# A change to a kernel

A Trainium2 kernel in raw Bass. Each change is traced through the code before it is run; then its result is given, and at the end why.

## The inputs

From the reference program:

~~~python
D_MODEL = 1024
BATCH = 1
SEQ = 256
DEPTH = 2
CONV_CH = D_MODEL // 2
CONV_WIDTH = 31
NSA_HEADS = 8
NSA_KV_HEADS = 2
HEAD_DIM = (D_MODEL // 2) // NSA_HEADS
CMP_BLOCK = 32
CMP_STRIDE = 16
CMP_HIDDEN = 256
SEL_BLOCK = 64
SEL_TOP_N = 16
WINDOW = 512
Q_BLOCK = 128
FORCE_SCORE = 1e4
SHORT_CONV_WIDTH = 3
MEM_LEN = 256
XA_HEADS = 4
XA_HEAD_DIM = D_MODEL // XA_HEADS
N_GROUPS = 4
EXPERTS_PER_GROUP = 8
N_EXPERTS = N_GROUPS * EXPERTS_PER_GROUP
EXPERT_HIDDEN = D_MODEL // 2
EXPERT_TOP_K = 2
DISPATCH_ROWS = 256
DN_ALPHA = (2 * DEPTH) ** 0.25
DN_BETA = (8 * DEPTH) ** -0.25
LN_EPS = 1e-5
NEG_INF = -1e30
KV_COLS = NSA_KV_HEADS * HEAD_DIM
EVEN_SPLIT_SIZES = (CONV_CH, CONV_CH, NSA_HEADS * HEAD_DIM, KV_COLS, KV_COLS, KV_COLS, KV_COLS, KV_COLS, KV_COLS, 3 * NSA_HEADS)
EVEN_IN_COLS = sum(EVEN_SPLIT_SIZES)
kernel_name = 'hybrid_conformer_nsa_shortconv_hmoe'
~~~

The reference program's inputs, by name, type and shape:

~~~text
x: float32 [1, 256, 1024]
mem: float32 [1, 256, 1024]
mem_wk: float32 [1024, 1024]
mem_wv: float32 [1024, 1024]
ev_w_in: float32 [1, 1024, 2328]
ev_conv_w: float32 [1, 31, 512]
ev_conv_b: float32 [1, 512]
ev_cnorm_g: float32 [1, 512]
ev_cnorm_b: float32 [1, 512]
ev_cmp_pe_k: float32 [1, 32, 64]
ev_cmp_w1_k: float32 [1, 2048, 256]
ev_cmp_w2_k: float32 [1, 256, 64]
ev_cmp_pe_v: float32 [1, 32, 64]
ev_cmp_w1_v: float32 [1, 2048, 256]
ev_cmp_w2_v: float32 [1, 256, 64]
ev_w_out: float32 [1, 1024, 1024]
od_w_in: float32 [1, 1024, 3072]
od_conv_w: float32 [1, 3, 1024]
od_w_out: float32 [1, 1024, 1024]
ln_mix_g: float32 [2, 1024]
ln_mix_b: float32 [2, 1024]
xa_wq: float32 [2, 1024, 1024]
xa_wo: float32 [2, 1024, 1024]
ln_xa_g: float32 [2, 1024]
ln_xa_b: float32 [2, 1024]
moe_wg: float32 [2, 1024, 4]
moe_bg: float32 [2, 4]
moe_we: float32 [2, 1024, 4, 8]
moe_be: float32 [2, 4, 8]
moe_w1: float32 [2, 32, 1024, 512]
moe_w3: float32 [2, 32, 1024, 512]
moe_w2: float32 [2, 32, 512, 1024]
ln_ffn_g: float32 [2, 1024]
ln_ffn_b: float32 [2, 1024]
~~~

## The kernel

This version passes the check below. Parts that the changes do not touch are left out, as marked.

~~~python
import math
from contextlib import ExitStack
import concourse.bass as bass
from concourse import mybir
F32 = mybir.dt.float32
BF16 = mybir.dt.bfloat16
U32 = mybir.dt.uint32
I32 = mybir.dt.int32
ACT = mybir.ActivationFunctionType
ALU = mybir.AluOpType
AX = mybir.AxisListType.X
P = 128
D = 1024
S = 256
TT = S // P
KC = D // P
DEPTH = 2
# ... lines 18 to 26 left out
NG = 4
EPG = 8
NE = NG * EPG
CAP = 32
Q = 4
# ... lines 32 to 39 left out
ALPHA = (2 * DEPTH) ** 0.25
# ... lines 41 to 46 left out
class Steps:
    def __init__(self, eng, sem):
        self.eng, self.sem, self.n = eng, sem, 0
    def mark(self, ins):
        ins.then_inc(self.sem, 1)
        self.n += 1
        return self.n
    def wait(self, n=None):
        self.eng.wait_ge(self.sem, self.n if n is None else n)
    def do(self, ins):
        self.mark(ins)
        self.wait()
def program(nc, T, out):
    ctx = ExitStack()
    with ctx:
        def sb(name, shape, dt=F32):
            return ctx.enter_context(nc.sbuf_tensor(name, shape, dt))
        def sem(name):
            return ctx.enter_context(nc.semaphore(name))
# ... lines 66 to 80 left out
        xT = sb("xT", [P, KC, S])
# ... lines 82 to 98 left out
        scr = sb("scr", [P, 2, S])
# ... lines 100 to 102 left out
        ones = sb("ones", [P, P])
# ... lines 104 to 110 left out
        half = sb("half", [P, TT])
        iota = sb("iota", [P, S + 1])
        eps = sb("eps", [P, 1])
        round_caps = sb("round_caps", [P, ROUNDS])
        u = sb("u", [P, S])
        rows1, rows2 = u[:, 0:P], u[0:C_ALL, P:2 * P]
        cw = sb("cw", [P, TAPS * CC])
        cols = sb("cols", [P, C_ALL])
# ... lines 119 to 124 stand in the diff
        topi = sb("topi", [P, TT, 2, 8], U32)
        topf = sb("topf", [P, TT, 2, 8])
        other = sb("other", [P, TT, NG])
        e01 = sb("e01", [P, TT, 2, NE])
        rs = sb("rs", [P, 8, TT])
        mask = sb("mask", [P, TT, NE])
        place = sb("place", [P, TT, NE])
        gate = sb("gate", [P, TT, NE])
        beyond = sb("beyond", [NE, ROUNDS])
        units_of = sb("units_of", [NE, 1])
        units = sb("units", [1, DEPTH, 2, NE + 1], I32)
        def carve(t, shapes):
            flat = t[:].rearrange({3: "p a b -> p (a b)", 4: "p a b c -> p (a b c)", 5: "p a b c d -> p (a b c d)"}[len(t.shape)])
            at, found = 0, []
            for names, sizes in shapes:
# ... lines 140 to 142 left out
                v_ = flat[:, at:at + n]
# ... lines 144 to 148 left out
        xgT, hid, hidT, th, glu, y, comb, disp, dispg = carve(xT, [
# ... lines 150 to 156 left out
        bn = sb("bn", [P, TT, Q, 6])
        mv = sb("mv", [P, TT, 2])
        rstd = sb("rstd", [P, TT, 1])
# ... lines 160 to 162 left out
        banks = [ctx.enter_context(nc.psum_tensor(f"bank{i}", [P, 512], F32)) for i in range(8)]
# ... lines 164 to 174 left out
        small_loaded = sem("small_loaded")
        bias_loaded = sem("bias_loaded")
# ... lines 177 to 203 left out
        ln_rstd = sem("ln_rstd")
        n_ready = sem("n_ready")
# ... lines 206 to 210 left out
        x_ready = [sem(f"x_ready{t}") for t in range(TT)]
        xT_by_dve = sem("xT_by_dve")
        xT_by_act = sem("xT_by_act")
        gexp_in = sem("gexp_in")
        gexp = sem("gexp")
        eexp_in = sem("eexp_in")
# ... lines 217 to 222 stand in the diff
        units_ready = sem("units_ready")
        class Family:
            def __init__(self, name):
                self.hid_done = sem(f"{name}_hid_done")
                self.tanh_done = sem(f"{name}_tanh_done")
# ... lines 228 to 239 left out
        families = [Family(f"moe{L}") for L in range(DEPTH)]
        slot_of, slot_uses, slot_last = {}, [0] * SLOTS, [None] * SLOTS
        order = []
        bank_of, fills, rotation = {}, [0] * 8, [0]
# ... lines 244 to 246 left out
        def slot(key):
            return slot_ap(slot_of[key][0])
        def wait_loaded(eng, key):
            s, n = slot_of[key]
            eng.wait_ge(loaded[s], 16 * n)
        def claim(pe, key, bank=None):
            b = rotation[0] if bank is None else bank
            if bank is None:
                rotation[0] = (b + 1) % 8
            if fills[b]:
                pe.wait_ge(bank_drained[b], fills[b])
            fills[b] += 1
            bank_of[key] = (b, fills[b])
            return banks[b]
        def filled(ins, key):
            ins.then_inc(bank_filled[bank_of[key][0]], 1)
        def wait_filled(eng, key):
            b, n = bank_of[key]
            eng.wait_ge(bank_filled[b], n)
            return banks[b]
        def drained(ins, key):
            ins.then_inc(bank_drained[bank_of[key][0]], 1)
        def wait_drained(eng, key):
            b, n = bank_of[key]
            eng.wait_ge(bank_drained[b], n)
# ... lines 272 to 278 left out
        def _(sp):
# ... lines 280 to 331 left out
            for L in range(DEPTH):
# ... lines 333 to 380 left out
                for e in range((TURNS - 2) * SETS, NE - SETS):
                    next_expert(e, e % SETS)
                for e in range(NE - SETS, NE):
# ... lines 384 to 387 left out
                at[0] = slots[(NE - SETS) % SETS][0]
            for t in range(TT):
                for done, h in enumerate((1, 0)):
                    hh = slice(512 * h, 512 * (h + 1))
# ... lines 392 to 395 left out
        def _(pe):
            mm = nc.tensor.matmul
            used = [0]
            def release(ins, key):
                assert order[used[0]] == key, (order[used[0]], key)
                used[0] += 1
                ins.then_inc(weights_used, 1)
            def keep_warm(ps, n):
# ... lines 404 to 415 stand in the diff
                    if h == 0:
                        keep_warm(ps, warm)
                        if key[0] == "n":
                            normal(key[1], t)
                    if key[0] == "x":
                        pe.wait_ge(x_loaded[t], 16)
                    for k in range(4):
                        cols_ = src[:, t, :].rearrange("p (q k) -> p k q", k=KC)[:, 4 * h + k, :]
                        ins = nc.tensor.transpose(ps[:, k * P:(k + 1) * P], cols_, ident[:, :])
                    filled(ins, (key, t, h))
            def transposed(key, src):
                for t in range(TT):
                    turned(key, src, t)
            AS_TURNED = [k for c in range(4) for k in (4 + c, c)]
            def fresh_part(i, k, t):
                c, h = k % 4, k // 4
                if c < 3:
                    pe.wait_ge((xT_by_act, xT_by_dve)[h], 3 * (TT * i + t) + c + 1)
                else:
                    wait_drained(pe, (("n", i), t, h))
            def wait_xT(key):
                for t in range(TT):
                    for h in range(2):
                        wait_drained(pe, (key, t, h))
            def by_weight(fresh, wkey, c0, rhs, ps, last):
                w = slot(wkey)[:, 0:KC * last].rearrange("p (k n) -> p k n", k=KC)
                for k in AS_TURNED:
                    if fresh is not None:
                        for t in range(TT):
# ... lines 445 to 451 stand in the diff
                    ws.append(slot(f"{name}{'ab'[h]}").rearrange("p (k n) -> p k n", k=KC))
                for t in range(TT):
                    for h in range(2):
                        ps = claim(pe, ("f", i, t, h))
                        for k in range(KC):
                            ins = mm(ps[:, :], oT[:, k, t * P:(t + 1) * P], ws[h][:, k, :], start=(k == 0), stop=(k == KC - 1))
# ... lines 458 to 463 stand in the diff
            def signal_release(key, tile):
                b, n = bank_of[tile]
                pe.wait_ge(bank_filled[b], n)
                release(pe.nop(), key)
            pe.wait_ge(zero_ready, 1)
# ... lines 469 to 471 left out
            for c in range(CC):
                ps = claim(pe, ("a", c))
                if c == 0:
                    keep_warm(ps, 4)
# ... lines 476 to 478 left out
                by_weight(None, "av", c * P, xT, ps[:, 0:S], 512)
            wait_loaded(pe, "ag")
            for c in range(CC):
                filled(by_weight(None, "ag", c * P, xT, banks[bank_of[("a", c)][0]][:, S:2 * S], 512), ("a", c))
# ... lines 483 to 485 left out
            ps = claim(pe, ("cols",))
            nc.tensor.transpose(ps[:, 0:TAPS * CC], rows1[0:TAPS * CC, :], ident[0:TAPS * CC, 0:TAPS * CC])
            filled(nc.tensor.transpose(ps[:, 128:128 + C_ALL], rows2[0:C_ALL, :], ident[0:C_ALL, 0:C_ALL]), ("cols",))
# ... lines 489 to 624 left out
            pe.wait_ge(small_loaded, 16 * 12)
# ... lines 626 to 641 left out
            for r in range(2):
                ps = claim(pe, ("sc", r))
                rr = slice(r * HD, (r + 1) * HD)
                for t in range(TT):
                    for c in range(CC):
                        ins = mm(ps[:, (t * CC + c) * 16:(t * CC + c) * 16 + NCMP], qT[rr, c, t * P:(t + 1) * P],
                                 k_cmpT[rr, c // 2, 0:NCMP], start=True, stop=True)
                filled(ins, ("sc", r))
# ... lines 650 to 654 left out
            signal_release("mv1", ("mv", 1, 1))
# ... lines 656 to 661 left out
                if c > 0:
                    weigh(c - 1)
                attend(c)
            weigh(CC - 1)
            rotation[0] = 0
# ... lines 667 to 672 stand in the diff
                        for part in "chb":
                            wait_loaded(pe, f"od_{part}{h}")
                        for c in range(4):
                            ps = claim(pe, ("odc", 4 * h + c))
                            by_weight(2 if h == 0 and c == 0 else None, f"od_c{h}", c * P, xT, ps[:, 0:S], 512)
                            filled(by_weight(None, f"od_h{h}", c * P, xT, ps[:, S:2 * S], 512), ("odc", 4 * h + c))
                            ps = claim(pe, ("odb", 4 * h + c))
                            filled(by_weight(None, f"od_b{h}", c * P, xT, ps[:, 0:S], 512), ("odb", 4 * h + c))
                        signal_release(f"od_c{h}", ("odb", 4 * h + 3))
                        release(pe.nop(), f"od_h{h}")
# ... lines 683 to 689 stand in the diff
                    if j % 2 == 0:
                        wait_loaded(pe, wkey)
                    ps = claim(pe, ("xq", L, j))
                    for c in range(2):
                        ins = by_weight(3 * L if j + c == 0 else None, wkey, ((2 * j + c) % 4) * P, xT, ps[:, c * S:(c + 1) * S], 512)
                    filled(ins, ("xq", L, j))
                    if j % 2:
                        signal_release(wkey, ("xq", L, j))
                def xscores(h):
                    wait_drained(pe, ("xq", L, h))
                    ps = claim(pe, ("xs", L, h))
                    for t in range(TT):
                        for c in range(2):
                            ins = mm(ps[:, t * S:(t + 1) * S], qxT[:, 2 * h + c, t * P:(t + 1) * P],
                                     mem_kT[:, 2 * h + c, :], start=(c == 0), stop=(c == 1))
                    filled(ins, ("xs", L, h))
                def xattend(h):
                    pe.wait_ge(prob_ready, 2 * CC + L * XH + h + 1)
                    ps = claim(pe, ("xp", L, h))
# ... lines 709 to 712 left out
                    filled(ins, ("xp", L, h))
                def xweigh(h):
                    wait_drained(pe, ("xp", L, h))
                    ps = claim(pe, ("xo", L, h))
                    for c in range(2):
                        for m in range(2):
                            ins = mm(ps[:, c * S:(c + 1) * S], mem_v[:, m, (2 * h + c) * P:(2 * h + c + 1) * P],
                                     probT[:, h % 2, 0, m, :], start=(m == 0), stop=(m == 1))
                    filled(ins, ("xo", L, h))
                xqueries(0)
                xqueries(1)
                if L == 0:
                    for j in range(4):
                        wait_drained(pe, ("mk", j))
                        wait_drained(pe, ("mv", j % 2, j // 2))
# ... lines 728 to 740 left out
                xweigh(1)
                xattend(3)
                xweigh(2)
                xweigh(3)
                for h in range(XH):
# ... lines 746 to 761 stand in the diff
                    mm(acc[q][:, t * n:(t + 1) * n], residual[:, :], x[:, t, q * n:(q + 1) * n],
                       start=False, stop=False, skip_group_check=True)
                for q in range(Q):
                    mm(acc[q][:, :], zero16[:, 0:P], zero16[:, :], start=True, stop=False, skip_group_check=True)
                pe.wait_ge(x_ready[0], 3 * L + 2)
# ... lines 767 to 769 left out
                ps = claim(pe, ("pos", L))
                pe.wait_ge(bank_drained[7], fills[7])
                pe.wait_ge(mask_ready, TT * (L + 1))
                mm(ps[:, 0:NE], tri[:, :], mask[:, 0, :], start=True, stop=True)
                mm(ps[:, NE:2 * NE], tri[:, :], mask[:, 1, :], start=True, stop=False)
                filled(mm(ps[:, NE:2 * NE], ones[:, :], mask[:, 0, :], start=False, stop=True), ("pos", L))
                bX, b1, _, bY = banks[4:8]
                for t in range(TT):
                    ins = mm(bY[0:NE, 0:ROUNDS], mask[:, t, :], ones[:, 0:ROUNDS], start=(t == 0), stop=(t == TT - 1))
                ins.then_inc(counted, 1)
                pe.wait_ge(x_ready[1], 3 * L + 2)
# ... lines 781 to 785 left out
                qs = [slice(q * CAP, (q + 1) * CAP) for q in range(Q)]
# ... lines 787 to 825 left out
                mm(bY[0:1, 64 + NE:64 + 2 * NE], units_of[:, :], tri[0:NE, 0:NE], start=True, stop=True).then_inc(first_ready, 1)
# ... lines 827 to 874 left out
                for q in range(Q):
                    filled(mm(acc[q][:, 0:8], zero16[:, 0:P], zero16[:, 0:8], start=False, stop=True, skip_group_check=True),
                           ("f", 3 * L + 2, q))
                if L + 1 < DEPTH:
                    turned(("n", 3 * L + 2), x, 0, 14)
                    turned(("n", 3 * L + 2), x, 1, 4)
        def gain(st, v, i, t):
            v.wait_ge(gb_loaded, 32 * (i + 1))
            for h in range(2):
                wait_filled(v, (("n", i), t, h))
            return st.mark(nc.vector.tensor_tensor(x[:, t, :], x[:, t, :], gb[:, 0, :], ALU.mult))
        def gain_bias(st, v, i, t, multiplied=None):
            st.wait(gain(st, v, i, t) if multiplied is None else multiplied)
            nc.vector.tensor_tensor(x[:, t, :], x[:, t, :], gb[:, 1, :], ALU.add).then_inc(x_ready[t], 1)
        def row_rstd(v, i, t, groups):
            nc.vector.bn_aggr(out=mv[:, t, :], in_=bn[:, t, 0:groups, :].rearrange("p a b -> p (a b)")).then_inc(ln_stats, 1)
        def to_xT(st, v, i, t):
            ps = wait_filled(v, (("n", i), t, 1))
            for k in range(4, KC):
                ins = nc.vector.tensor_scalar(xT[:, k, t * P:(t + 1) * P], ps[:, (k - 4) * P:(k - 3) * P],
                                              lngT[:, i, 0, k:k + 1], lngT[:, i, 1, k:k + 1], ALU.mult, ALU.add)
# ... lines 896 to 938 stand in the diff
            return 2 * Q if i == LAST else Q + Q // 2
        def moe_norm_dve(st, v, i):
            L, n = i // 3, D // Q
            def stats(t, qs):
                for q in qs:
                    ps = wait_filled(v, ("f", i, q))
                    nc.vector.bn_stats(out=bn[:, t, q, :], in_=ps[:, t * n:(t + 1) * n]).then_inc(bank_stats, 1)
            def moments(t):
                v.wait_ge(bank_stats, 2 * Q * L + Q * (t + 1))
                row_rstd(v, i, t, Q)
            def shifts(t):
                v.wait_ge(ln_rstd, 2 * i + t + 1)
                nc.vector.scalar_tensor_tensor(out=shift[:, t, :], in0=mv[:, t, 0:1], scalar=-1.0, in1=rstd[:, t, :],
                                               op0=ALU.mult, op1=ALU.mult).then_inc(row_scale[t], 1)
            stats(0, range(Q))
            moments(0)
            stats(1, MOE_ORDER[:2])
            shifts(0)
            stats(1, MOE_ORDER[2:])
            moments(1)
            if i < LAST:
# ... lines 960 to 962 left out
                for q in range(2):
                    ps = banks[bank_of[("f", i, q)][0]]
# ... lines 965 to 967 left out
                    v.sem_inc(bank_drained[bank_of[("f", i, q)][0]], 1)
# ... lines 969 to 972 left out
            else:
                v.wait_ge(gb_loaded, 32 * (i + 1))
                for t in range(TT):
                    for done, h in enumerate((1, 0)):
                        hh = slice(512 * h, 512 * (h + 1))
                        v.wait_ge(act_plain[t], (Q, Q // 2)[t] * L + 2 * (done + 1))
                        st.do(nc.vector.tensor_tensor(x[:, t, hh], x[:, t, hh], gb[:, 0, hh], ALU.mult))
                        nc.vector.tensor_tensor(x[:, t, hh], x[:, t, hh], gb[:, 1, hh], ALU.add).then_inc(out_ready, 1)
                        if t + done == 0:
                            shifts(1)
        def moe_norm_act(a, i):
            L, n = i // 3, D // Q
            for t in range(TT):
                a.wait_ge(row_scale[t], L + 1)
                for done, q in enumerate(MOE_ORDER):
                    if t == 1 and i < LAST and q < 2:
                        continue
# ... lines 990 to 992 left out
                    ins = nc.scalar.activation(x[:, t, q * n:(q + 1) * n], ps[:, t * n:(t + 1) * n], ACT.Identity,
                                               scale=rstd[:, t, :], bias=shift[:, t, :])
                    ins.then_inc(act_plain[t], 1)
            if i < LAST:
                a.wait_ge(act_plain[1], Q // 2 * (L + 1))
                for q in (2, 3):
                    a.sem_inc(bank_drained[bank_of[("f", i, q)][0]], 1)
# ... lines 1000 to 1005 stand in the diff
                    if k < 3:
                        ins.then_inc(xT_by_act, 1)
                drained(ins, (("n", i), t, 0))
        @block.vector
        def _(v):
            st = Steps(v, dve_step)
            tt, ts, stt, cp = nc.vector.tensor_tensor, nc.vector.tensor_scalar, nc.vector.scalar_tensor_tensor, nc.vector.tensor_copy
# ... lines 1013 to 1015 left out
            nc.vector.memset(g8[:, :, :], NEG)
            st.do(nc.vector.memset(pc[:, :, :, :], 0.0))
            zeros_set = st.n
            for t in range(TT):
                for h in range(2):
                    if h:
                        ps = wait_filled(v, (("x",), t, h))
                        drained(cp(xT[:, 4 * h:4 * h + 4, t * P:(t + 1) * P], ps[:, :].rearrange("p (k s) -> p k s", k=4)), (("x",), t, h))
            for c in range(CC):
                v.wait_ge(sig_ready, c + 1)
                ps = banks[bank_of[("a", c)][0]]
                drained(stt(out=aT[:, c, PAD:PAD + S], in0=scr[:, c % 2, :], scalar=1.0, in1=ps[:, 0:S], op0=ALU.add, op1=ALU.mult), ("a", c))
            ps = wait_filled(v, ("cols",))
            ts(cw[:, 0:TAPS * CC], ps[:, 0:TAPS * CC], 0.5, None, ALU.mult)
            drained(cp(cols[:, :], ps[:, P:P + C_ALL]), ("cols",))
            wait_drained(v, ("cols",))
            for t in range(TT):
                ps = wait_filled(v, (("mem",), t, 1))
                drained(cp(memT[:, 4:8, t * P:(t + 1) * P], ps[:, :].rearrange("p (k s) -> p k s", k=4)), (("mem",), t, 1))
# ... lines 1035 to 1044 left out
            for k in range(TAPS):
                for c in range(CC):
# ... lines 1047 to 1051 left out
                    st.wait(base + (k - 1) * CC + c + 1)
# ... lines 1053 to 1067 left out
            drained(ins, ("cmean",))
            wait_drained(v, ("cmean",))
            for c in range(CC):
                tt(aT[:, c, PAD:PAD + S], oT[:, c, :], oT[:, c, :], ALU.mult).then_inc(sq_ready, 1)
# ... lines 1072 to 1075 left out
            st.wait()
            for c in range(CC):
                ts(oT[:, c, :], oT[:, c, :], cols[:, C_CG + c:C_CG + c + 1], cols[:, C_CN + c:C_CN + c + 1],
                   ALU.mult, ALU.add).then_inc(convn_ready, 1)
# ... lines 1080 to 1082 left out
            st.wait()
            for c in range(CC):
                ts(oT[:, c, :], oT[:, c, :], 0.5, None, ALU.mult).then_inc(a_out, 1)
# ... lines 1086 to 1091 left out
            drained(tt(gt, gt, hh, ALU.mult), ("ch",))
            v.wait_ge(gelu_tanh, 1)
            stt(out=hh, in0=gt, scalar=1.0, in1=hh, op0=ALU.add, op1=ALU.mult).then_inc(gelu_out, 1)
# ... lines 1095 to 1097 left out
            st.wait(zeros_set)
            v.wait_ge(consts_ready, 2)
            gv = gates[:, :, :].rearrange("p t (h b) -> p t h b", b=3)
            for r in range(2):
# ... lines 1102 to 1108 left out
                drained(ins, ("sc", r))
# ... lines 1110 to 1130 left out
            def soft_in(c):
                o = 32 + 16 * (c % 2)
                ps = wait_filled(v, ("s", c, 0))
                nc.vector.tensor_reduce(stat[:, o:o + 4], ps[:, :].rearrange("p (n k) -> p n k", n=4), AX, ALU.max, negate=True).then_inc(neg_max, 1)
                for r in range(2):
                    ps = wait_filled(v, ("s", c, 1 + r))
                    nc.vector.tensor_reduce(stat[:, o + 8 + 2 * r:o + 10 + 2 * r], ps[:, :].rearrange("p (b k) -> p b k", b=2),
                                            AX, ALU.max, negate=True).then_inc(neg_max, 1)
            def soft_out(c, t):
# ... lines 1140 to 1149 left out
                st.do(tt(s2, s2, gv[:, t, 2 * c:2 * c + 2, 1:3], ALU.mult))
                pv = weights[c % 2][:, :, t, 0:2 * n].rearrange("p r (b k) -> p r b k", b=2)
                tt(pv, pv, s2.unsqueeze(3).to_broadcast([P, 2, 2, n]), ALU.mult).then_inc(prob_ready, 1)
            def evac_pU(c):
                ps = wait_filled(v, ("pT", c, 2))
                drained(cp(probT[:, 0, :, :, P:S], ps[:, :].rearrange("p (b k q) -> p b k q", b=2, k=2)), ("pT", c, 2))
            soft_in(0)
            for c in range(CC):
                soft_out(c, 0)
                soft_out(c, 1)
# ... lines 1160 to 1165 stand in the diff
                    for c in range(KC):
                        pch = wait_filled(v, ("odc", c))
                        v.wait_ge(od_c, c + 1)
                        ub = aT[:, c % 2, PAD - 2:PAD + S]
                        st.do(tt(aT[:, c % 2, PAD:PAD + S], scr[:, c % 2, :], pch[:, S:2 * S], ALU.mult))
                        w = [cols[:, C_OD + 8 * k + c:C_OD + 8 * k + c + 1] for k in range(3)]
                        drained(ts(u[:, :], ub[:, 2:2 + S], w[2], None, ALU.mult), ("odc", c))
                        wait_drained(v, ("odc", c))
                        for k in (1, 0):
# ... lines 1175 to 1181 stand in the diff
                    nc.vector.tensor_reduce(stat[:, o:o + 2], ps[:, :].rearrange("p (t k) -> p t k", t=2), AX, ALU.max, negate=True).then_inc(neg_max, 1)
                def x_out(h):
                    o = 32 + 8 * (h % 2)
                    wait_drained(v, ("xs", L, h))
                    s2 = stat[:, o + 2:o + 4]
                    st.do(nc.vector.reciprocal(s2, s2))
                    pv = prob[:, h % 2, :, 0:S]
                    tt(pv, pv, s2.unsqueeze(2).to_broadcast([P, 2, S]), ALU.mult).then_inc(prob_ready, 1)
                x_in(0)
                for h in range(XH):
                    x_out(h)
                    if h + 1 < XH:
                        x_in(h + 1)
                    ps = wait_filled(v, ("xp", L, h))
# ... lines 1196 to 1213 stand in the diff
                    st.do(nc.vector.max(top[:, t, 1, :], every))
                    st.do(nc.vector.max_index(topi[:, t, 1, :], top[:, t, 1, :], every))
                def two_experts(t):
                    st.do(cp(topf[:, t, 1, 0:2], topi[:, t, 1, 0:2]))
# ... lines 1218 to 1234 stand in the diff
                def column(t_, e):
                    return t_[:, :, bass.ds(e, 1)] if not isinstance(e, int) else t_[:, :, e:e + 1]
                def build(e, r):
                    at_ = slice(1, 1 + CAP) if isinstance(r, int) else bass.ds(r * CAP + 1, CAP)
                    tt(disp, iota[:, at_].unsqueeze(1).to_broadcast([P, TT, CAP]),
                       column(place, e).to_broadcast([P, TT, CAP]), ALU.is_equal).then_inc(fam.disp_built, 1)
                def weight(e):
                    tt(dispg, disp.unsqueeze(2).to_broadcast([P, TT, Q, CAP]),
                       column(gate, e).unsqueeze(3).to_broadcast([P, TT, Q, CAP]), ALU.mult).then_inc(fam.disp_gated, 1)
                def take(fam, xg):
                    nc.vector.transpose(xg, banks[4][:, 0:S].rearrange("p (q k) -> p k q", k=KC)).then_inc(fam.gathered, 1)
                def silu_in(fam):
                    stt(out=glu, in0=th, scalar=1.0, in1=banks[5][0:P // 2, 0:S], op0=ALU.add, op1=ALU.mult).then_inc(fam.glu_done, 1)
                def glu_out(fam):
                    for a in range(2):
                        ins = stt(out=hid[a * 64:(a + 1) * 64, :], in0=glu[:, a * P:(a + 1) * P], scalar=0.5,
                                  in1=banks[5][P // 2:P, a * P:(a + 1) * P], op0=ALU.mult, op1=ALU.mult)
# ... lines 1252 to 1264 left out
                drained(stt(out=place[:, :, :], in0=pv, scalar=1.0, in1=mask[:, :, :], op0=ALU.add, op1=ALU.mult), ("pos", L))
# ... lines 1266 to 1269 left out
                nc.vector.tensor_reduce(units_of[:, :], beyond[:, :], AX, ALU.add).then_inc(units_of_ready, 1)
# ... lines 1271 to 1276 left out
                cp(units[0:1, L, :, 0:NE], banks[7][0:1, 64:64 + 2 * NE].rearrange("p (f e) -> p f e", f=2)).then_inc(units_ready, 1)
# ... lines 1278 to 1285 left out
                st.wait()
# ... lines 1287 to 1308 left out
                v.sem_inc(fam.disp_built, 1)
# ... lines 1310 to 1313 left out
        def _(a):
            st = Steps(a, act_step)
            act, cp = nc.scalar.activation, nc.scalar.copy
            for t in range(TT):
                ps = wait_filled(a, (("x",), t, 0))
                drained(cp(xT[:, 0:4, t * P:(t + 1) * P], ps[:, :].rearrange("p (k s) -> p k s", k=4)), (("x",), t, 0))
            for c in range(CC):
# ... lines 1321 to 1323 left out
                act(scr[:, c % 2, :], ps[:, S:2 * S], ACT.Tanh, scale=0.5).then_inc(sig_ready, 1)
            for t in range(TT):
                ps = wait_filled(a, (("mem",), t, 0))
                drained(cp(memT[:, 0:4, t * P:(t + 1) * P], ps[:, :].rearrange("p (k s) -> p k s", k=4)), (("mem",), t, 0))
# ... lines 1328 to 1330 left out
            for j in range(2):
                ps = wait_filled(a, ("q", j))
                drained(nc.scalar.mul(qT[:, 2 * j:2 * j + 2, :], ps[:, :].rearrange("p (c s) -> p c s", c=2), HD ** -0.5), ("q", j))
# ... lines 1334 to 1341 left out
            a.sem_inc(bank_drained[bank_of[("z",)][0]], 1)
# ... lines 1343 to 1345 left out
            drained(ins, ("k",))
            for t in range(TT):
# ... lines 1348 to 1350 left out
                drained(ins, ("v", t))
            for j in range(4):
                ps = wait_filled(a, ("mk", j))
                drained(nc.scalar.mul(mem_kT[:, 2 * j:2 * j + 2, :], ps[:, :].rearrange("p (c s) -> p c s", c=2), (D // XH) ** -0.5), ("mk", j))
            ps = wait_filled(a, ("cvar",))
            drained(act(scr[:, 0, :], ps[:, 0:S], ACT.Sqrt, bias=eps[:, :]), ("cvar",))
# ... lines 1357 to 1361 left out
            def exps(c):
# ... lines 1363 to 1377 left out
                drained(ins, ("s", c, 0))
                for r in range(2):
# ... lines 1380 to 1385 left out
                    drained(ins, ("s", c, 1 + r))
            def evac_pT(c):
                for r in range(2):
                    ps = wait_filled(a, ("pT", c, r))
                    st.mark(cp(probT[:, r, :, 0, 0:P], ps[:, 0:2 * P].rearrange("p (b q) -> p b q", b=2)))
                    drained(cp(pcT[:, r, :], ps[0:16, 2 * P:4 * P]), ("pT", c, r))
                ps = wait_filled(a, ("pT", c, 3))
                drained(cp(probT[:, 1, :, :, P:S], ps[:, :].rearrange("p (b k q) -> p b k q", b=2, k=2)), ("pT", c, 3))
            def evac_mv(t, h):
                ps = wait_filled(a, ("mv", t, h))
                drained(cp(mem_v[:, t, h * 512:(h + 1) * 512], ps[:, :]), ("mv", t, h))
            evac_mv(0, 0)
            ps = wait_filled(a, ("chT",))
            drained(cp(ghidT[:, :, :], ps[:, 0:P].rearrange("p (c n) -> p c n", c=2)), ("chT",))
# ... lines 1400 to 1402 left out
            drained(nc.scalar.mul(v_cmp[0:NCMP, :, :], ps[0:NCMP, 64:64 + 2 * HD].rearrange("p (g n) -> p g n", g=2), 0.5), ("c2",))
# ... lines 1404 to 1408 left out
            for c in range(CC):
                if c + 1 < CC:
                    exps(c + 1)
                if c > 0:
                    ps = wait_filled(a, ("o", c - 1))
                    drained(cp(oT[:, CC + c - 1, :], ps[:, 0:S]), ("o", c - 1))
                evac_pT(c)
            ps = wait_filled(a, ("o", CC - 1))
            drained(cp(oT[:, 2 * CC - 1, :], ps[:, 0:S]), ("o", CC - 1))
            for L in range(DEPTH):
                if L == 1:
                    for c in range(KC):
# ... lines 1421 to 1423 left out
                        cp(scr[:, c % 2, :], ps[:, 0:S]).then_inc(od_c, 1)
                if L == 0:
                    a.wait_ge(small_loaded, 16 * 12)
                norm_act(a, 3 * L)
                def evac_xq(j):
                    ps = wait_filled(a, ("xq", L, j))
                    drained(cp(qxT[:, 2 * j:2 * j + 2, :], ps[:, :].rearrange("p (c s) -> p c s", c=2)), ("xq", L, j))
                def xexps(h):
# ... lines 1432 to 1437 left out
                    drained(act(prob[:, h % 2, 1, 0:S], ps[:, S:2 * S], ACT.Exp, bias=stat[:, o + 1:o + 2], accum_out=stat[:, o + 3:o + 4]), ("xs", L, h))
                def evac_xo(h):
                    ps = wait_filled(a, ("xo", L, h))
                    drained(cp(oT[:, 2 * h:2 * h + 2, :], ps[:, :].rearrange("p (c s) -> p c s", c=2)), ("xo", L, h))
# ... lines 1442 to 1461 left out
                def first_half(fam, n1):
                    a.wait_ge(fam.hid_done, n1)
                    act(th, banks[5][0:P // 2, 0:S], ACT.Tanh, scale=0.5).then_inc(fam.tanh_done, 1)
                def second_half(fam, n1, cb, yy):
                    a.wait_ge(fam.comb_done, n1)
                    cp(cb, banks[7][:, S:2 * S]).then_inc(fam.comb_ready, 1)
                    a.wait_ge(fam.y_done, n1)
                    cp(yy, banks[7][:, 0:D // Q]).then_inc(fam.y_ready, 1)
# ... lines 1470 to 1486 left out
        def _(g):
# ... lines 1488 to 1495 left out
            def small(dst, src):
                g.dma_start(dst, src).then_inc(small_loaded, 16)
# ... lines 1498 to 1502 left out
            for m in range(2):
                for s, n in enumerate(("ln_mix", "ln_xa", "ln_ffn")):
                    dst = lngT[:, :, m, :].rearrange("p (l s) k -> p s l k", s=3)[:, s, :, :]
                    g.dma_start(dst, T[f"{n}_{'gb'[m]}"].rearrange("l (p k) -> p l k", k=KC)).then_inc(small_loaded, 16)
            g.dma_start(rbias[:, :, 0:NG], T["moe_bg"].unsqueeze(0).to_broadcast([P, DEPTH, NG])).then_inc(bias_loaded, 16)
            g.dma_start(rbias[:, :, NG:NG + NE], T["moe_be"].rearrange("l g e -> l (g e)").unsqueeze(0).to_broadcast([P, DEPTH, NE])).then_inc(bias_loaded, 16)
# ... lines 1509 to 1525 left out
            def load_gb(i):
                n = ("ln_mix", "ln_xa", "ln_ffn")[i % 3]
                for m in range(2):
                    g.dma_start(gb[:, m, :], T[f"{n}_{'gb'[m]}"][i // 3:i // 3 + 1, :].to_broadcast([P, D])).then_inc(gb_loaded, 16)
            def norm(i):
                for t in range(TT):
                    g.wait_ge(ln_stats, 2 * i + t + 1)
                    st.do(nc.gpsimd.tensor_scalar(vare[:, t, :], mv[:, t, 1:2], EPS, None, ALU.add))
                    nc.gpsimd.tensor_tensor(rstd[:, t, :], vare[:, t, :], half[:, t:t + 1], ALU.pow).then_inc(ln_rstd, 1)
# ... lines 1535 to 1546 left out
            for i in range(LN_COUNT):
# ... lines 1548 to 1550 left out
                if i + 1 < LN_COUNT:
                    for t in range(TT):
                        g.wait_ge(x_ready[t], i + 1)
# ... lines 1554 to 1571 left out
~~~

## The check

Each version is built for the chip and then run in the instruction-level simulator with its race detector on. The run must end, and the outputs must be finite and agree with the reference within bounds. A version can fail by a data race, a semaphore race, a deadlock, NaN or inf, wrong values, a read of memory that it has not written, or a refusal by the build. The simulator fills memory that was never written with NaN and refuses most reads of bytes that still belong to an earlier tile.

## Change 1, to the kernel above

~~~diff
--- before.py
+++ after.py
@@ -119,6 +119,7 @@
         lngT = sb("lngT", [P, LN_COUNT, 2, KC])
         wr = sb("wr", [P, DEPTH, KC, NG + NE])
         rbias = sb("rbias", [P, DEPTH, NG + NE])
+        wr_sum = sb("wr_sum", [P, DEPTH, NG + NE])
         lg = sb("lg", [P, TT, NG, EPG])
         g8 = sb("g8", [P, TT, 8])
         top = sb("top", [P, TT, 2, 8])
@@ -217,6 +218,7 @@
         eexp = sem("eexp")
         mask_ready = sem("mask_ready")
         xa_done = sem("xa_done")
+        wr_folded = sem("wr_folded")
         counted = sem("counted")
         units_of_ready = sem("units_of_ready")
         first_ready = sem("first_ready")
@@ -404,12 +406,15 @@
                 for _ in range(n):
                     mm(ps[:, :], zero16[:, 0:P], zero16[:, :], start=True, stop=True)
             def normal(i, t):
-                if i % 3 == 2:
+                if i % 3 == 1:
+                    for h in range(2):
+                        wait_drained(pe, ("f", i, t, h))
+                elif i % 3 == 2:
                     pe.wait_ge(act_plain[t], sum((Q, Q // 2)[t] for j in range(2, i + 1, 3)))
                     if t == 1:
                         pe.wait_ge(dve_plain, Q // 2 * (i // 3 + 1))
                 else:
-                    pe.wait_ge(n_ready, 2 * (2 * (i // 3) + i % 3) + t + 1)
+                    pe.wait_ge(n_ready, 4 * (i // 3) + t + 1)
             def turned(key, src, t, warm=0):
                 for h in range(2):
                     ps = claim(pe, (key, t, h))
@@ -445,7 +450,7 @@
                             fresh_part(fresh, k, t)
                     ins = mm(ps, w[:, k, c0:c0 + P], rhs[:, k, :], start=(k == 4), stop=(k == 3))
                 return ins
-            def out_projection(name, i):
+            def out_projection(name, i, between=None):
                 ws = []
                 for h in range(2):
                     wait_loaded(pe, f"{name}{'ab'[h]}")
@@ -458,6 +463,8 @@
                         filled(ins, ("f", i, t, h))
                         if t == 1 and h == 0:
                             turned(("n", i), x, 0)
+                            if between is not None:
+                                between()
                     if t == 1:
                         signal_release(f"{name}a", ("f", i, 1, 0))
                         signal_release(f"{name}b", ("f", i, 1, 1))
@@ -667,6 +674,11 @@
             pe.wait_ge(a_out, CC)
             for c in range(CC):
                 wait_drained(pe, ("o", c))
+            def fold_router():
+                ps = claim(pe, ("fold",))
+                pe.wait_ge(wr_folded, 1)
+                n = 2 * DEPTH * (NG + NE)
+                filled(mm(ps[:, 0:n], ones[:, :], scr[:, :, :].rearrange("p a s -> p (a s)")[:, S:S + n], start=True, stop=True), ("fold",))
             for L in range(DEPTH):
                 if L == 1:
                     for h in range(2):
@@ -683,7 +695,7 @@
                         release(pe.nop(), f"od_b{h}")
                     for c in range(KC):
                         wait_drained(pe, ("odb", c))
-                out_projection(f"wo_mix{L}", 3 * L)
+                out_projection(f"wo_mix{L}", 3 * L, fold_router if L == 0 else None)
                 turned(("n", 3 * L), x, 1, 10)
                 def xqueries(j):
                     wkey = f"xq{L}{j // 2}"
@@ -746,16 +758,23 @@
                     wait_drained(pe, ("xo", L, h))
                 pe.nop().then_inc(xa_done, 1)
                 out_projection(f"xo{L}", 3 * L + 1)
-                def logits(t, warm=0):
-                    ps = claim(pe, ("lg", L, t))
-                    keep_warm(ps, warm)
-                    for k in AS_TURNED:
-                        fresh_part(3 * L + 1, k, t)
-                        ins = mm(ps[:, 0:NG + NE], xT[:, k, t * P:(t + 1) * P], wr[:, L, k, :], start=(k == 4), stop=(k == 3))
-                    filled(ins, ("lg", L, t))
-                logits(0)
-                turned(("n", 3 * L + 1), x, 1, 7)
-                logits(1, 6)
+                def logits(t, part):
+                    if part == 0:
+                        claim(pe, ("lg", L, t))
+                        for h in range(2):
+                            wait_drained(pe, (("n", 3 * L + 1), t, h))
+                    ps = banks[bank_of[("lg", L, t)][0]]
+                    for k in range(4 * part, 4 * part + 4):
+                        ins = mm(ps[:, 0:NG + NE], xT[:, k, t * P:(t + 1) * P], wr[:, L, k, :], start=(k == 0), stop=(k == KC - 1))
+                    if part == 1:
+                        filled(ins, ("lg", L, t))
+                if L == 0:
+                    wait_drained(pe, ("fold",))
+                logits(0, 0)
+                turned(("n", 3 * L + 1), x, 1)
+                logits(0, 1)
+                logits(1, 0)
+                logits(1, 1)
                 acc = [claim(pe, ("f", 3 * L + 2, q), bank=q) for q in range(Q)]
                 def start_sum(q, t):
                     n = D // Q
@@ -896,43 +915,43 @@
                 if k < KC - 1:
                     ins.then_inc(xT_by_dve, 1)
             drained(ins, (("n", i), t, 1))
-        def norm_dve(st, v, i, between=None, behind=None):
+        def norm_stats(st, v, i, t, h):
+            if i and h == 0:
+                v.wait_ge(x_ready[t], i)
+            key = ("f", i, t, h)
+            ps = wait_filled(v, key)
+            xx = x[:, t, h * 512:(h + 1) * 512]
+            drained(nc.vector.scalar_tensor_tensor(out=xx, in0=xx, scalar=ALPHA, in1=ps[:, :], op0=ALU.mult, op1=ALU.add), key)
+            wait_drained(v, key)
+            st.mark(nc.vector.bn_stats(out=bn[:, t, h, :], in_=xx))
+        def norm_dve(st, v, i, behind=None):
             if i == 0:
                 v.wait_ge(small_loaded, 16 * 12)
-            def stats(t, h):
-                if i and h == 0:
-                    v.wait_ge(x_ready[t], i)
-                key = ("f", i, t, h)
-                ps = wait_filled(v, key)
-                xx = x[:, t, h * 512:(h + 1) * 512]
-                drained(nc.vector.scalar_tensor_tensor(out=xx, in0=xx, scalar=ALPHA, in1=ps[:, :], op0=ALU.mult, op1=ALU.add), key)
-                wait_drained(v, key)
-                st.mark(nc.vector.bn_stats(out=bn[:, t, h, :], in_=xx))
             def plain(t):
                 st.wait()
                 row_rstd(v, i, t, 2)
                 v.wait_ge(ln_rstd, 2 * i + t + 1)
                 nc.vector.tensor_scalar(x[:, t, :], x[:, t, :], mv[:, t, 0:1], rstd[:, t, :], ALU.subtract, ALU.mult).then_inc(n_ready, 1)
-            stats(0, 0)
-            stats(0, 1)
+            norm_stats(st, v, i, 0, 0)
+            norm_stats(st, v, i, 0, 1)
             plain(0)
-            stats(1, 0)
+            norm_stats(st, v, i, 1, 0)
             to_xT(st, v, i, 0)
             gain_bias(st, v, i, 0)
-            stats(1, 1)
-            if between is None:
-                plain(1)
-                to_xT(st, v, i, 1)
-            else:
-                st.wait()
-                row_rstd(v, i, 1, 2)
-                between()
-                v.wait_ge(ln_rstd, 2 * i + 2)
-                nc.vector.tensor_scalar(x[:, 1, :], x[:, 1, :], mv[:, 1, 0:1], rstd[:, 1, :], ALU.subtract, ALU.mult).then_inc(n_ready, 1)
+            if behind is not None:
                 behind()
-                to_xT(st, v, i, 1)
-                return
+            norm_stats(st, v, i, 1, 1)
+            plain(1)
+            to_xT(st, v, i, 1)
             gain_bias(st, v, i, 1)
+        def raw_to_xT(v, i, t):
+            ps = wait_filled(v, (("n", i), t, 1))
+            drained(nc.vector.tensor_copy(xT[:, 4:KC, t * P:(t + 1) * P], ps[:, :].rearrange("p (k s) -> p k s", k=4)), (("n", i), t, 1))
+        def row_plain(st, v, i, t):
+            v.wait_ge(ln_rstd, 2 * i + t + 1)
+            for h in range(2):
+                wait_filled(v, (("n", i), t, h))
+            return st.mark(nc.vector.tensor_scalar(x[:, t, :], x[:, t, :], mv[:, t, 0:1], rstd[:, t, :], ALU.subtract, ALU.mult))
         MOE_ORDER = (2, 3, 0, 1)
         LAST = LN_COUNT - 1
         def moe_plain_by_act(i):
@@ -1000,6 +1019,9 @@
         def norm_act(a, i):
             for t in range(TT):
                 ps = wait_filled(a, (("n", i), t, 0))
+                if i % 3 == 1:
+                    drained(nc.scalar.copy(xT[:, 0:4, t * P:(t + 1) * P], ps[:, :].rearrange("p (k s) -> p k s", k=4)), (("n", i), t, 0))
+                    continue
                 for k in range(4):
                     ins = nc.scalar.activation(xT[:, k, t * P:(t + 1) * P], ps[:, k * P:(k + 1) * P], ACT.Identity,
                                                scale=lngT[:, i, 0, k:k + 1], bias=lngT[:, i, 1, k:k + 1])
@@ -1160,6 +1182,34 @@
                 if c + 1 < CC:
                     soft_in(c + 1)
                 evac_pU(c)
+            NR = NG + NE
+            def fold_router():
+                v.wait_ge(small_loaded, 16 * 12)
+                flat = scr[:, :, :].rearrange("p a s -> p (a s)")
+                for L in range(DEPTH):
+                    for m in (1, 0):
+                        w = wr[:, L, :, :] if m == 0 else flat[:, 0:KC * NR // 2].rearrange("p (k n) -> p k n", n=NR)
+                        sums = flat[:, S + (2 * L + m) * NR:S + (2 * L + m + 1) * NR]
+                        for half in range(2):
+                            ks = slice(4 * half, 4 * half + 4)
+                            dst = w[:, ks, :] if m == 0 else w
+                            st.do(tt(dst, wr[:, L, ks, :], lngT[:, 3 * L + 1, m, ks].unsqueeze(2).to_broadcast([P, 4, NR]), ALU.mult))
+                            if m == 1:
+                                part = sums if half == 0 else e01[:, :, :, :].rearrange("p t m e -> p (t m e)")[:, 0:NR]
+                                st.do(nc.vector.tensor_reduce(part, w.rearrange("p k n -> p n k"), AX, ALU.add))
+                                if half == 1:
+                                    st.do(tt(sums, sums, part, ALU.add))
+                            elif half == 1:
+                                st.do(nc.vector.tensor_reduce(sums, w.rearrange("p k n -> p n k"), AX, ALU.add))
+                st.wait()
+                v.sem_inc(wr_folded, 1)
+            def take_fold():
+                ps = wait_filled(v, ("fold",))
+                v.wait_ge(bias_loaded, 32)
+                for L in range(DEPTH):
+                    ts(wr_sum[:, L, :], ps[:, 2 * L * NR:(2 * L + 1) * NR], -1.0, None, ALU.mult)
+                    ins = tt(rbias[:, L, :], rbias[:, L, :], ps[:, (2 * L + 1) * NR:(2 * L + 2) * NR], ALU.add)
+                drained(ins, ("fold",))
             for L in range(DEPTH):
                 if L == 1:
                     st.do(nc.vector.memset(aT[:, 0:2, PAD - 2:PAD], 0.0))
@@ -1175,7 +1225,9 @@
                             st.do(stt(out=u[:, :], in0=ub[:, k:k + S], scalar=w[k], in1=u[:, :], op0=ALU.mult, op1=ALU.add))
                         ps = wait_filled(v, ("odb", c))
                         drained(tt(oT[:, c, :], u[:, :], ps[:, 0:S], ALU.mult), ("odb", c))
-                norm_dve(st, v, 3 * L)
+                if L == 0:
+                    fold_router()
+                norm_dve(st, v, 3 * L, take_fold if L == 0 else None)
                 def x_in(h):
                     ps = wait_filled(v, ("xs", L, h))
                     o = 32 + 8 * (h % 2)
@@ -1196,18 +1248,25 @@
                     drained(cp(probT[:, h % 2, 0, :, :], ps[:, :].rearrange("p (m s) -> p m s", m=2)), ("xp", L, h))
                 fam = families[L]
                 def group_logits(t):
-                    if t == 0:
-                        v.wait_ge(bias_loaded, 32)
+                    i = 3 * L + 1
+                    v.wait_ge(ln_rstd, 2 * i + t + 1)
                     ps = wait_filled(v, ("lg", L, t))
-                    st.do(tt(g8[:, t, 0:NG], ps[:, 0:NG], rbias[:, L, 0:NG], ALU.add))
-                    drained(tt(lg[:, t, :, :], ps[:, NG:NG + NE].rearrange("p (g e) -> p g e", g=NG),
-                               rbias[:, L, NG:NG + NE].rearrange("p (g e) -> p g e", g=NG), ALU.add), ("lg", L, t))
+                    every = lg[:, t, :, :].rearrange("p g e -> p (g e)")
+                    groups = g8[:, t, 0:NG]
+                    for dst, c0, c1 in ((groups, 0, NG), (every, NG, NG + NE)):
+                        ins = stt(out=dst, in0=wr_sum[:, L, c0:c1], scalar=mv[:, t, 0:1], in1=ps[:, c0:c1], op0=ALU.mult, op1=ALU.add)
+                        if c0 == 0:
+                            st.mark(ins)
+                    drained(ins, ("lg", L, t))
+                    st.wait()
+                    st.do(stt(out=groups, in0=groups, scalar=rstd[:, t, :], in1=rbias[:, L, 0:NG], op0=ALU.mult, op1=ALU.add))
                     st.do(nc.vector.max(top[:, t, 0, :], g8[:, t, :]))
-                    st.do(nc.vector.max_index(topi[:, t, 0, :], top[:, t, 0, :], g8[:, t, :]))
+                    st.mark(nc.vector.max_index(topi[:, t, 0, :], top[:, t, 0, :], g8[:, t, :]))
+                    wait_drained(v, ("lg", L, t))
+                    st.do(stt(out=every, in0=every, scalar=rstd[:, t, :], in1=rbias[:, L, NG:NG + NE], op0=ALU.mult, op1=ALU.add))
                 def one_group(t):
                     st.do(cp(topf[:, t, 0, 0:1], topi[:, t, 0, 0:1]))
                     st.do(ts(other[:, t, :], iota[:, 0:NG], topf[:, t, 0, 0:1], NEG, ALU.not_equal, ALU.mult))
-                    wait_drained(v, ("lg", L, t))
                     st.do(tt(lg[:, t, :, :], lg[:, t, :, :], other[:, t, :].unsqueeze(2).to_broadcast([P, NG, EPG]), ALU.add))
                 def two_best(t):
                     every = lg[:, t, :, :].rearrange("p g e -> p (g e)")
@@ -1218,17 +1277,29 @@
                     st.do(tt(e01[:, t, :, :], iota[:, 0:NE].unsqueeze(1).to_broadcast([P, 2, NE]),
                              topf[:, t, 1, 0:2].unsqueeze(2).to_broadcast([P, 2, NE]), ALU.is_equal))
                     tt(mask[:, t, :], e01[:, t, 0, :], e01[:, t, 1, :], ALU.add).then_inc(mask_ready, 1)
-                def first_tile():
-                    one_group(0)
-                    two_best(0)
-                norm_dve(st, v, 3 * L + 1, lambda: group_logits(0), first_tile)
-                two_experts(0)
-                multiplied = gain(st, v, 3 * L + 1, 1)
-                group_logits(1)
-                one_group(1)
-                two_best(1)
-                two_experts(1)
-                gain_bias(st, v, 3 * L + 1, 1, multiplied)
+                def route(t):
+                    group_logits(t)
+                    one_group(t)
+                    two_best(t)
+                    two_experts(t)
+                i = 3 * L + 1
+                norm_stats(st, v, i, 0, 0)
+                norm_stats(st, v, i, 0, 1)
+                st.wait()
+                row_rstd(v, i, 0, 2)
+                norm_stats(st, v, i, 1, 0)
+                raw_to_xT(v, i, 0)
+                st.wait(row_plain(st, v, i, 0))
+                gain_bias(st, v, i, 0)
+                norm_stats(st, v, i, 1, 1)
+                st.wait()
+                row_rstd(v, i, 1, 2)
+                raw_to_xT(v, i, 1)
+                plain_made = row_plain(st, v, i, 1)
+                route(0)
+                route(1)
+                st.wait(plain_made)
+                gain_bias(st, v, i, 1)
                 def exponents():
                     ts(rs[:, 0, :], top[:, :, 0, 0], -1.0, None, ALU.mult).then_inc(gexp_in, 1)
                     tt(rs[:, 2, :], top[:, :, 1, 1], top[:, :, 1, 0], ALU.subtract).then_inc(eexp_in, 1)
~~~

### Trace

**Step 1. The hunks in order.**
- SBUF gains `wr_sum` [128,2,36] F32; semaphore `wr_folded` is added.
- `normal`: norms with `i % 3 == 1` wait on the drains of ("f",i,t,h). Norms with `i % 3 == 0` wait `n_ready` at `4*(i//3)+t+1`.
- `out_projection` gets `between`. The PE `fold_router` claims ("fold",) and multiplies `ones` by `scr` columns 256..399.
- `logits(t, part)` replaces `logits(t, warm)`: it waits on the drains of (("n",i),t,h) instead of calling `fresh_part`.
- `norm_dve` is split into `norm_stats` and the rest; `raw_to_xT` and `row_plain` are new.
- `norm_act`: for `i % 3 == 1` one copy and `continue`.
- The DVE `fold_router` writes `scr`, `e01` and `wr`; `take_fold` writes `wr_sum` and `rbias`.
- `group_logits` is reworked with `mv`, `rstd`, `wr_sum`; the DVE sequence for norm 3L+1 is written out in line.

**Step 2. Fold arithmetic.** NR = 36. Does the scratch overlap the sums? Scratch is flat 0..143 and sums are 256 + (2L+m)*36, ending at 400 of 512. Within a layer, m=1 runs first and reads the unscaled `wr`; m=0 then scales it in place, half by half, and reduces all 8 k at half 1. `take_fold` reads columns 2L*36 as the gain sum, negated, and (2L+1)*36 as the bias sum. With `wr_sum` negative, logits = rstd*(x·W' − mean*ΣW') + bias, the layer-norm identity. The second part goes to `e01`, written before it is read. The algebra holds.

**Step 3. Fold ordering.** Each DVE step uses `st.do`, and `st.wait(); v.sem_inc(wr_folded, 1)` follows them. The PE has `pe.wait_ge(wr_folded, 1)` before its matmul. `wr` and `lngT` are covered by `small_loaded` 192 as far as the printed loads show; the load of `wr` itself is in left-out lines. Could the fold block the PE? The DVE folds before `norm_dve(0)`, needing nothing of the PE's projection, and the PE issues the fold after `turned(("n",0), x, 0)`, which `to_xT(0)` needs. `take_fold` follows that and precedes `norm_stats(1,1)`. The bank is released by `drained(ins, ("fold",))`. No cycle.

**Step 4. Banks in layer 0.** `rotation[0] = 0`: f00→0, f01→1, f10→2, turned t=0→3,4, fold→5, f11→6, turned t=1→7,0. Every reuse goes through `bank_drained` in `claim`. The claim of ("pos",L) needs bank 4 by rotation; the lines just before it are left out. Even before the change the natural rotation in layer 0 (8 + 16 + 10 claims) would have given 2, a bank held by `acc`. A reset must therefore lie there, and the shift of one claim does not reach it.

**Step 5. Raw transpose for i = 1.** The PE waits on both ("f",1,t,h) drains, so `x` holds the raw sum. `row_plain` overwrites `x` only after `wait_filled(v, (("n", i), t, h))` for both halves, so the transposes have finished. `mv` was written by `bn_aggr`, ordered through `ln_stats` and `ln_rstd`. `st.wait(row_plain(...))` precedes the gain for tile 0, and `st.wait(plain_made)` for tile 1. `bn_stats` reads of `x` complete under `st.wait()`. This access pattern is ordered.

**Step 6. `group_logits`.** The `groups` write is marked and waited with `st.wait()` before its re-read; `every` is re-read after `wait_drained(v, ("lg", L, t))`. `ps` is the only PSUM tensor input of each `stt`. Legal.

**Step 7. Counts removed with the old code: `xT_by_act` and `xT_by_dve`.** `norm_act` formerly incremented `xT_by_act` three times per (i,t) under `if k < 3`; `to_xT` incremented `xT_by_dve` three times under `if k < KC - 1`. For i = 1 the new code takes `continue` on ACT and `raw_to_xT` on the DVE, neither of which increments them. Who still waits by the old numbering? `fresh_part` is untouched: `pe.wait_ge((xT_by_act, xT_by_dve)[h], 3 * (TT * i + t) + c + 1)`.
- i = 0, the `xq` matmuls of layer 0: waits of 1..6 against 6 increments. Met.
- i = 1: no caller is left, since `logits` dropped it.
- i = 2, `by_weight(2 if h == 0 and c == 0 else None, ...)` at the head of layer 1: the first k of `AS_TURNED` is 4, so h=1, c=0, t=0, a wait for `xT_by_dve >= 3*4+1 = 13`.

Supply up to there: norm 0 gives 6, norm 1 gives 0, norm 2 gives at most 6. Total 12.

**Step 8. Could anything supply the 13th?** Norm 3 would, but its DVE part follows the layer 1 loop on ("odc", c). Its `v.wait_ge(od_c, c + 1)` and `wait_filled(v, ("odc", c))` need exactly the matmuls held behind this wait. Could left-out lines add increments elsewhere? In the passing code the numbering is 6 per norm, and surplus increments would have let `fresh_part` pass before the data was written. The printed producers account for the number. The suspicion stands: the PE stops for ever.

**Step 9. `n_ready`.** It was incremented four times per layer (norms 3L and 3L+1). `row_plain` now marks `dve_step` instead, leaving two per layer. For i = 3, t = 0 the wait is `4*1+0+1 = 5`; at that point supply is 2 + 1 = 3. The DVE's `to_xT` for that tile waits for the PE's transpose. That is a second deadlock, reached only if the first were absent.

**Step 10. Remaining waits.** `ln_stats` and `ln_rstd` keep two per norm; `x_ready` keeps one per tile through `gain_bias` in every norm but the last; `gb_loaded` is unchanged. Layer 0 therefore runs through.

**Step 11. Weighing.** Layer 0's new accesses appear ordered and in bounds. At the start of layer 1 the PE waits for 13 on a semaphore that can reach only 12, on every schedule, and the DVE and ACT then wait for the PE. A further short count on `n_ready` lies behind it. The forecast is a deadlock.

Verdict before the run: it deadlocks (chance of passing: 3 in 100).

### Result

The version deadlocked.

~~~text
DeadlockException: Deadlock detected!
simulate(): machine quiescent with 11 timeline(s) still parked — deadlock:
  Core 0: DVE waits for PE, PE waits for DVE.
  The program has branches, so an instruction said to be still to come may never run.
  Core 0: DVE is stuck at I-4576 (EventSemaphore, just before kernel.py:1220): bank_filled0 (Sem111) is 15 and must be >= 16. PE I-2529 (Matmult, kernel.py:451) would add 1, but comes 23 instructions after I-2499, where PE is stuck; 7 more instructions would add to it.
  Core 0: PE is stuck at I-2499 (EventSemaphore, just before kernel.py:451): xT_by_dve (Sem175) is 12 and must be >= 13. DVE I-4690 (TensorScalarPtr, kernel.py:913) would add 1, but comes 66 instructions after I-4576, where DVE is stuck; 5 more instructions would add to it.
  Core 0: PL is stuck at I-5687 (TensorScalarPtr, kernel.py:1604): ln_stats (Sem163) is 6 and must be >= 7. DVE I-4681 (BNStatsAggregate, kernel.py:909) would add 1, but comes 61 instructions after I-4576, where DVE is stuck; 5 mor
~~~

## Trying a fix

Steps 7 and 8 found it: PE I-2499 waits in `fresh_part` for `xT_by_dve` 13 with 12 supplied, holding `bank_filled0` at 15 for the DVE. A repair must number only counting norms, also for `xT_by_act`, and mend the `n_ready` threshold of step 9.

~~~diff
--- before.py
+++ after.py
@@ -415,5 +415,5 @@
                         pe.wait_ge(dve_plain, Q // 2 * (i // 3 + 1))
                 else:
-                    pe.wait_ge(n_ready, 4 * (i // 3) + t + 1)
+                    pe.wait_ge(n_ready, 2 * (i // 3) + t + 1)
             def turned(key, src, t, warm=0):
                 for h in range(2):
@@ -436,5 +436,5 @@
                 c, h = k % 4, k // 4
                 if c < 3:
-                    pe.wait_ge((xT_by_act, xT_by_dve)[h], 3 * (TT * i + t) + c + 1)
+                    pe.wait_ge((xT_by_act, xT_by_dve)[h], 3 * (TT * (i - (i + 1) // 3) + t) + c + 1)
                 else:
                     wait_drained(pe, (("n", i), t, h))
~~~

Norms 0, 2 and 3 now start their `xT_by_act` and `xT_by_dve` waits at counts 1, 7 and 13, right after the 0, 6 and 12 increments of the norms before them. Norm 3 waits for `n_ready` 3 and 4, which its own two increments reach. The thresholds stay exact, so none passes early. Remaining risks are a wait on these semaphores in left-out lines and layer 1's folded logits, which have not run yet. Neither seems likely. Chance of passing: 88 in 100.

The patched version passed the check.

The pass confirms that both layers now run to the end with outputs within bounds, the folded logits of layer 1 included. It does not prove the `n_ready` hunk alone, nor behaviour on a chip, where the patched version was not run. The patch cures the fault: each wait again names its own tile's increment, no order is added, and nothing of the change is given up. The printed code shows no further place to mend.

## Why change 1 failed

The rule that decides the case comes from the code: a wait's value must be reachable by increments that do not themselves depend on what the waiter does after that wait. Before the change every norm that `fresh_part` could name made the same number of increments, so a threshold could be computed from the norm's index alone. `n_ready` obeys the same rule. A chip would hang too; the Trainium skill's page on debugging hangs lists unsatisfiable semaphore waits as a cause (not run).

The trace in hindsight. The forecast was right. Steps 7 and 8 decided it, and both hold against the message.

Step 9's second fault is real in the code, but no run reached it. The patched version asks for 3 where norm 3 supplies it.

The result settles step 8's doubt about unseen increments of `xT_by_dve`. `ln_stats` at 6 after three norms agrees with step 10. Step 7's 6 increments for norm 2 rested partly on left-out lines; the printed 12 confirms them for `xT_by_dve`. The reset of the rotation that step 4 inferred still rests on left-out lines.

To carry over. When a change moves some iterations to a path that no longer increments a shared semaphore, recompute every remaining wait whose value is derived from the iteration index, the later iterations included. Here both `xT_by_dve`/`xT_by_act` and `n_ready` needed it.
